# A change to a kernel

A Trainium2 kernel in Tile. Each change is traced through the code before it is run; then its result is given, and at the end why.

## The inputs

From the reference program:

~~~python
D_MODEL = 1024
BATCH = 1
SEQ = 256
DEPTH = 2
GRID_W = 64
CTX_LEN = 256
CHUNK = 128
GM_HEADS = 4
GM_HD = 64
GM_W = GM_HEADS * GM_HD
ATT_HEADS = 8
KV_HEADS = 2
HEAD_DIM = 64
Q_PER_KV = ATT_HEADS // KV_HEADS
ATT_W = ATT_HEADS * HEAD_DIM
KV_W = KV_HEADS * HEAD_DIM
WINDOW = 128
ROPE_BASE = 10000.0
SSM_HEADS = 4
SSM_HD = 64
SSM_W = SSM_HEADS * SSM_HD
SSM_GROUPS = 2
SSM_STATE = 128
BC_W = SSM_GROUPS * SSM_STATE
CONV_K = 5
XBC_W = SSM_W + 2 * BC_W
MIX_W = GM_W + ATT_W + SSM_W
IN_SIZES = (GM_W, GM_W, ATT_W, KV_W, KV_W, SSM_W, XBC_W, 2 * SSM_HEADS)
IN_W = 2 * GM_W + ATT_W + 2 * KV_W + SSM_W + XBC_W + 2 * SSM_HEADS
D_FF = 2816
N_EXPERTS = 8
TOP_K = 2
N_DENSE = (DEPTH + 1) // 2
N_MOE = DEPTH // 2
EPS = 1e-6
kernel_name = "hybrid_parallel_mixer_dit_trunk"
~~~

The reference program's inputs, by name, type and shape:

~~~text
x: float32 [1, 256, 1024]
c: float32 [1, 1024]
ctx: float32 [1, 256, 1024]
c_ctx: float32 [1024]
w_mod: float32 [2, 1024, 6144]
b_mod: float32 [2, 6144]
norm1_g: float32 [2, 1024]
norm2_g: float32 [2, 1024]
w_in: float32 [2, 1024, 2312]
w_out: float32 [2, 1024, 1024]
gm_v_g: float32 [2, 256]
gm_ws: float32 [2, 4, 128, 128]
gm_bs: float32 [2, 4, 128]
att_q_g: float32 [2, 64]
att_k_g: float32 [2, 64]
att_sink: float32 [2, 8]
ssm_conv_w: float32 [2, 5, 768]
ssm_conv_b: float32 [2, 768]
ssm_dt_bias: float32 [2, 2, 4]
ssm_a_log: float32 [2, 2, 4]
ssm_d: float32 [2, 4]
ssm_norm_g: float32 [2, 256]
ffn_w_gate: float32 [1, 1024, 2816]
ffn_w_up: float32 [1, 1024, 2816]
ffn_w_down: float32 [1, 2816, 1024]
moe_router: float32 [1, 1024, 8]
moe_w_gate: float32 [1, 8, 1024, 2816]
moe_w_up: float32 [1, 8, 1024, 2816]
moe_w_down: float32 [1, 8, 2816, 1024]
~~~

## The kernel

This version passes the check below. Parts that the changes do not touch are left out, as marked.

~~~python
import contextlib
from contextlib import ExitStack
import numpy as np
import concourse.bass as bass
import concourse.tile as tile
from concourse import mybir
F32 = mybir.dt.float32
F32R = mybir.dt.float32r
I32 = mybir.dt.int32
U32 = mybir.dt.uint32
AF = mybir.ActivationFunctionType
ALU = mybir.AluOpType
AX = mybir.AxisListType.X
PSUM = bass.MemoryType.PSUM
P = 128
D = 1024
KB = D // P
# ... lines 18 to 21 left out
NE = 8
# ... lines 23 to 27 left out
CONV_K = 5
GD = 264
# ... lines 30 to 32 left out
for _n, _w in (("ident", P), ("ones", P), ("tri_f", P), ("tri_b", P), ("block", P), ("rot", P), ("swap", P),
               ("iota", P), ("mask0", P), ("mask1", P), ("cos", LAT), ("sin", LAT)):
# ... lines 35 to 43 left out
def shape_constants():
# ... lines 45 to 65 left out
    put("iota", np.broadcast_to(i[None, :], (P, P)))
# ... lines 67 to 71 left out
    row, col = (t // 64).astype(f32), (t % 64).astype(f32)
# ... lines 73 to 82 left out
def pack(inp):
# ... lines 84 to 86 left out
    def fm(v):
        n = v.shape[-1] // P
        v = v.reshape(v.shape[:-1] + (n, P))
# ... lines 90 to 110 left out
    for n, src in (("dt_bias", "ssm_dt_bias"), ("a_log", "ssm_a_log"), ("sink", "att_sink")):
        put(n, np.broadcast_to(a[src].reshape(1, 16), (P, 16)))
# ... lines 113 to 136 left out
    mo[:, :, 2] = a["moe_w_down"][0].reshape(NE, NCH, 2, P, D).transpose(0, 1, 3, 2, 4).reshape(NE, NCH, P, 2048)
# ... lines 138 to 140 left out
class Order:
    def __init__(self):
        self.clk = 0.0
        self.chains = []
        self.seq = 0
    def spawn(self, gen, prio=5):
        self.seq += 1
        self.chains.append([prio, self.seq, self.clk, gen])
    def _step(self, c):
        try:
            c[2] = self.clk + next(c[3])
        except StopIteration:
            self.chains.remove(c)
    def poll(self):
        while True:
            ready = [c for c in self.chains if c[2] <= self.clk]
# ... lines 157 to 159 left out
    def wait(self, cond):
        self.poll()
        for _ in range(200000):
# ... lines 163 to 165 left out
            self.clk = max(self.clk, min(c[2] for c in self.chains))
# ... lines 167 to 176 left out
class Weights:
# ... lines 178 to 182 left out
        self.raw, self.hl, self.at = {}, {}, {}
    def _load(self):
        i = self.i_load
        _, src, width, _ = self.items[i]
        net = self.net
        if isinstance(src, tuple):
            _, p, c, j = src
            src = net.d["moe"][0, c, j] if p == NE - 1 else net.d["moe"][bass.ds(net.expert(p), 1), c, j].rearrange("e p f -> p (e f)")
        n = self.nload % self.nraw
        self.nload += 1
        pool, bufs = (net.wp, net.nraw) if n < net.nraw else (net.mk, net.MKRAW) if n < net.nraw + net.MKRAW else \
            (net.mp, self.nraw - net.nraw - net.MKRAW)
        t = pool.tile([P, WW if pool is net.wp else 2048], F32, tag="raw", name="wraw", bufs=bufs)
        net.nc.sync.dma_start(t[:, :width], src)
        self.raw[i] = t
        self.at[i] = net.o.clk
        self.raw_live += 1
        self.i_load += 1
    def _split(self):
        i = self.i_split
        _, _, width, split = self.items[i]
        self.i_split += 1
        if not split:
# ... lines 206 to 211 left out
        pool, bufs = (net.wp, 2) if n < 2 else (net.mp, self.nhi - 2)
        ww = WW if pool is net.wp else 2048
# ... lines 214 to 216 left out
        for h in range(n):
            cs = slice(width // n * h, width // n * (h + 1))
            nc.scalar.activation(hi[:, cs], t[:, cs], AF.Copy)
            nc.vector.tensor_tensor(lo[:, cs], t[:, cs], hi[:, cs].bitcast(F32), op=ALU.subtract)
        self.hi_live += 1
        if split > 1:
# ... lines 223 to 227 left out
    def advance(self, need=-1):
        while True:
# ... lines 230 to 235 left out
            if i < self.i_load and (not self.items[i][3] or self.hi_live < self.nhi and
                                       (i <= need or self.net.o.clk - self.at[i] > self.net.LAG[self.net.routed])):
# ... lines 238 to 259 left out
class Net:
# ... lines 261 to 265 left out
    def dump(self, name, ap, src=slice(None)):
        if name in self.dbg:
            self.nc.sync.dma_start(self.dbg[name][:, src] if src != slice(None) else self.dbg[name], ap)
    def G(self, shape=None, dt=F32, name="g"):
        return self.gp.tile(shape or [P, 512], dt, tag="g", name=name)
    def bulk(self, name):
        return self.pp.tile([P, 512], F32, tag="b", name=name, bufs=self.nb)
    def bank(self, name="ps"):
        return self.pp.tile([P, 512], F32, tag="c", name=name, bufs=self.nc_banks)
    def small(self, shape, name, dt=F32, bufs=2):
        return self.sp.tile(shape, dt, tag=name, name=name, bufs=bufs)
    def once(self, shape, name, dt=F32):
        return self.small(shape, name, dt, 1)
    def mm(self, out, l, r, start, stop):
        n = 1
        for x in r.shape[1:]:
            n *= x
        f = 1 if (l.dtype == F32R and n >= 256) else 4
        self.o.clk += f * max(n, 64) * 0.000422 + 0.002
        self.nc.tensor.matmul(out, l, r, start=start, stop=stop)
    def tp(self, out, src, n=P):
        self.o.clk += 0.11
        ident = self.c("ident")
        self.nc.tensor.transpose(out, src, ident if n == P else ident[0:n, 0:n])
    def c(self, name, a=0, b=None):
        o, w = CONSTS[name]
        return self.const[:, o + a:o + (w if b is None else b)]
    def par(self, name, a=0, b=None):
        o, w = PARAMS[name]
        return self.params[:, o + a:o + (w if b is None else b)]
# ... lines 296 to 326 left out
    def load_table(self):
        ins = getattr(self.last_act, "ins", self.last_act)
        if ins is None:
# ... lines 330 to 333 left out
    def split(self, hi, lo, src):
        self.nc.scalar.activation(hi, src, AF.Copy)
        self.nc.vector.tensor_tensor(lo, src, hi.bitcast(F32), op=ALU.subtract)
    def mods(self, l, ns):
        ps = self.bulk("modp")
        for i, n in enumerate(ns):
            if l == 0 and 0 < n < 4:
                self.o.clk += self.SU
                yield
            halves = [self.w.get(("mod", l, n, h)) for h in range(2)]
            for h in range(2):
                for g in range(4):
                    self.mm(ps[32 * g:32 * g + 32, :], self.csil[:, 2 * g + h, 6 - 2 * i:38 - 2 * i],
                            halves[h][:, 512 * g:512 * g + 512], i == 0 and h == 0, i == len(ns) - 1 and h == 1)
                    if g < 3:
                        self.o.clk -= 0.86
            self.w.done(2)
            yield
        rows = self.G(name="modrows")
        self.nc.scalar.activation(rows, ps, AF.Copy)
        self.o.spawn(self.mods_end(l, ns, rows), 1)
        yield
    def mods_end(self, l, ns, rows):
        nc = self.nc
        yield 0.8
        pt = self.bank("modt")
        for j in range(4):
            self.tp(pt[:, P * j:P * j + P], rows[:, P * j:P * j + P])
        m = self.modT[l]
        src = pt.rearrange("p (b g m) -> p b m g", b=4, g=4)
        for i, n in enumerate(ns):
            nc.vector.tensor_reduce(m[:, 4 * n:4 * n + 4, :], src[:, :, 2 * i:2 * i + 2, :], axis=AX, op=ALU.add)
        a, b = 4 * ns[0], 4 * ns[-1] + 4
        nc.vector.tensor_tensor(m[:, a:b, :], m[:, a:b, :],
                                self.par("b_mod", 48 * l + a, 48 * l + b).unsqueeze(2).to_broadcast([P, b - a, 2]), op=ALU.add)
        self.mods_done |= {(l, n) for n in ns}
    def norm(self, l, which, xready, halves=False):
        nc = self.nc
        ps = self.pp.tile([P, 512], F32, tag="n", name="ssq", bufs=1)
# ... lines 373 to 379 left out
        last = KB - 2 if halves else KB
        for k in range(last):
            yield from until(lambda: all((k, s) in xready for s in range(2)))
            if k % 2:
                sq = sums(k, 0, T)
                if halves:
# ... lines 386 to 399 left out
        def apply(ks, s, r):
            cs = slice(256 * s, 256 * s + 256)
            for k in ks:
                u = self.G(name="nu")
                nc.vector.scalar_tensor_tensor(u[:, cs], self.xT[k][:, cs], sc[:, k, s:s + 1], r, op0=ALU.mult, op1=ALU.mult)
                sh = m[:, a + k, s:s + 1]
                hi, lo = his[k][:, cs], los[k][:, cs]
                nc.scalar.activation(hi, u[:, cs], AF.Identity, bias=sh)
                if k % 2:
                    nc.scalar.activation(u[:, cs], u[:, cs], AF.Identity, bias=sh)
                    nc.gpsimd.tensor_tensor(lo, u[:, cs], hi.bitcast(F32), op=ALU.subtract)
                else:
                    nc.vector.scalar_tensor_tensor(lo, u[:, cs], sh, hi.bitcast(F32), op0=ALU.add, op1=ALU.subtract)
        if halves:
            for s in (1, 0):
# ... lines 415 to 417 left out
                if s == 1:
# ... lines 419 to 421 left out
                    r1 = self.rsqrt(ps[:, c0:c0 + 256], 1.0 / D, 256)[:, :256]
                    if mods_in():
                        sc = self.scales(l, which)
            if sc is None:
# ... lines 426 to 431 left out
            r0 = self.rsqrt(ps[:, :256], 1.0 / D, 256)[:, :256]
# ... lines 433 to 437 left out
        r = self.rsqrt(ps, 1.0 / D, T)
# ... lines 439 to 445 left out
    def scales(self, l, which):
        sc = self.small([P, KB, 2], "sc")
        gain = self.par("g1" if which == 0 else "g2", KB * l, KB * l + KB)
        self.nc.vector.scalar_tensor_tensor(sc, self.modT[l][:, 24 * which + 8:24 * which + 16, :], 1.0,
                                            gain.unsqueeze(2).to_broadcast([P, KB, 2]), op0=ALU.add, op1=ALU.mult)
# ... lines 451 to 467 left out
        ps = [self.bulk(n) for n in names]
# ... lines 469 to 475 left out
        self.ps = ps
    def mixer_fg(self, l):
# ... lines 478 to 489 left out
        o.wait(lambda: self.act is not None)
# ... lines 491 to 510 left out
    def fg_kv(self, l, act, y0):
# ... lines 512 to 514 left out
        self.nc.scalar.activation(vraw, vps, AF.Copy)
# ... lines 516 to 526 left out
    def fg_g(self, l, act, y0):
# ... lines 528 to 530 left out
        for tp in range(2):
            g = self.G(name="gv") if tp >= y0 // CTX else None
            for i in range(2):
# ... lines 534 to 537 left out
                if g is not None:
                    nc.scalar.activation(g[:, 256 * i:256 * i + 256], ps[:, :256], AF.Copy)
# ... lines 540 to 545 left out
    def fg_x(self, l, act, y0, c):
# ... lines 547 to 550 left out
        if all(t is not None for t in self.xbc):
# ... lines 552 to 558 left out
    def evac(self, name, y0):
        ts = []
        for j in range(2):
            t = self.G(name=name)
            self.nc.scalar.activation(t[:, y0:], self.ps[j][:, :T - y0], AF.Copy)
            ts.append(t)
        return ts
    def silus(self):
# ... lines 567 to 571 left out
        if sz is None:
            yield from until(lambda: self.sz is not None)
# ... lines 574 to 581 left out
    def outproj(self, l):
# ... lines 583 to 586 left out
        def split():
            for i in order:
                yield from until(lambda: self.mix[i] is not None)
                hi = self.G(dt=F32R, name="ahi")
                lo = self.G(dt=F32R, name="alo")
                self.split(hi[:, y0:], lo[:, y0:], self.mix[i][:, y0:])
                self.dump(f"mix{l}_{i}", self.mix[i][:, y0:], slice(y0, T))
                his.append(hi)
                los.append(lo)
                yield 0.1
        o.spawn(split(), 3)
        return his, los, order
    def outproj_fg(self, l, his, los, order, lat_only):
        o, y0 = self.o, self.y0
        o.wait(lambda: len(his) == 8)
        if lat_only:
            self.kax.close()
            self.mk = self.pools.enter_context(self.tc.tile_pool(name="mk", bufs=1, side="right", reuse_waits="tile"))
# ... lines 605 to 616 left out
    def residual(self, l, which, k, ps, y0, streams=(0, 1)):
# ... lines 618 to 623 left out
    def conv(self, blk, ps, c0):
# ... lines 625 to 629 left out
        nc.scalar.activation(xp[:, s0:, 2:258], ps[:, :T - c0].rearrange("p (s t) -> p s t", t=256), AF.Copy)
        acc = self.G(name="convacc")
        av = acc.rearrange("p (s t) -> p s t", t=256)[:, s0:, :]
        o = (l * 6 + blk) * CONV_K
        mid = CONV_K // 2
        nc.scalar.activation(acc[:, c0:], ps[:, :T - c0], AF.Identity, bias=self.col("conv_b", l * 6 + blk), scale=self.col("conv_w", o + mid))
        for t in (0, 1, 3, 4):
            nc.vector.scalar_tensor_tensor(av, xp[:, s0:, t:t + 256], self.col("conv_w", o + t), av, op0=ALU.mult, op1=ALU.add)
        self.xbc[blk] = acc
# ... lines 639 to 669 left out
    def make_k(self, ps):
# ... lines 671 to 681 left out
        for kv in range(2):
            a, b = slice(64 * kv, 64 * kv + 64), slice(64 - 64 * kv, P - 64 * kv)
            nc.vector.tensor_copy(kd[kv][a, :], t[a, :])
            nc.scalar.activation(kd[kv][b, :], pw[b, :], AF.Copy)
        yield 2.0
        self.k = kd
    def make_v(self, vraw):
# ... lines 689 to 693 left out
        self.nc.scalar.activation(vtok, pv, AF.Copy)
        yield 1.0
        self.v = vtok
    def attention(self, b):
        nc, l, y0 = self.nc, self.l, self.y0
        kv = b // 2
        yield from until(lambda: self.k is not None and self.v is not None and self.q[b] is not None)
        qT, kd, vtok = self.q[b], self.k[kv], self.v
        out = self.G(name="att")
        hs = slice(8 * l + 2 * b, 8 * l + 2 * b + 2)
        def scores(s, qb):
            nk = 256 if s == 0 else 512
            q = qT[:, 256 * s - y0 + P * qb:256 * s - y0 + P * qb + P]
            mx = self.small([P, 2], "mx", bufs=4)
            S = []
            for h in range(2):
# ... lines 710 to 714 left out
                nc.vector.reduce_max(mx[:, h:h + 1], ps[:, :nk], axis=AX)
                S.append(ps)
            nm = self.small([P, 2], "nm", bufs=4)
            nc.vector.scalar_tensor_tensor(nm, mx, -0.125, self.nsink[:, hs], op0=ALU.mult, op1=ALU.min)
# ... lines 719 to 732 left out
        def turned(s, qb, pr, PT):
            nk = 256 if s == 0 else 512
            for h in range(2):
                pt = self.bank("PTp")
                for j in range(nk // P):
                    self.tp(pt[:, P * j:P * j + P], pr[h][:, P * j:P * j + P])
                for j in range(nk // 256):
                    src = pt[:, 256 * j:256 * j + 256].rearrange("p (j q) -> p j q", q=P)
                    nc.scalar.activation(PT[h][j][:, :, qb, :], src, AF.Copy)
        def values(s, PT):
# ... lines 743 to 748 left out
            nc.scalar.activation(out[:, 256 * s:256 * s + 256], po[:, :256], AF.Copy)
# ... lines 750 to 765 left out
    def gmlp_v(self, act, w, t, ps):
        whi, wlo = w
        his, los = act
        ts = slice(P * t, P * t + P)
        for k in range(KB):
            ws = slice(GD * k, GD * k + GD)
            self.mm(ps[:, :GD], his[k][:, ts], whi[:, ws], k == 0, False)
            self.mm(ps[:, :GD], his[k][:, ts], wlo[:, ws], False, False)
            self.mm(ps[:, :GD], los[k][:, ts], whi[:, ws], False, k == KB - 1)
        yield
    def gmlp_norm(self, g):
# ... lines 777 to 783 left out
        nc.vector.tensor_tensor(g.rearrange("p (a b) -> p a b", b=64), g.rearrange("p (a b) -> p a b", b=64),
                                r.unsqueeze(2).to_broadcast([P, 8, 64]), op=ALU.mult)
        nc.gpsimd.tensor_tensor(g.rearrange("p (a b) -> p a b", b=256), g.rearrange("p (a b) -> p a b", b=256),
                                self.gvg.unsqueeze(1).to_broadcast([P, 2, 256]), op=ALU.mult)
    def gmlp_s(self):
        nc, y0 = self.nc, self.y0
        yield from until(lambda: self.late and self.zdone and all(t is not None for t in self.vh[y0 // CTX:]))
# ... lines 791 to 800 left out
        for b in range(2):
# ... lines 802 to 809 left out
            nc.vector.tensor_tensor(o[:, y0:].rearrange("p (t i) -> p t i", i=P), ps[:, y0:].rearrange("p (t i) -> p t i", i=P),
                                    self.gbs[:, b, :].unsqueeze(1).to_broadcast([P, nt, P]), op=ALU.add)
# ... lines 812 to 814 left out
    def ssd_dt(self, dtp):
        nc, l = self.nc, self.l
        x = self.small([P, TB, 8], "dtx")
        nc.vector.tensor_tensor(x, dtp, self.par("dt_bias", 8 * l, 8 * l + 8).unsqueeze(1).to_broadcast([P, TB, 8]), op=ALU.add)
# ... lines 819 to 835 left out
        nc.vector.tensor_tensor(da, dt, self.acoef[:, 8 * l:8 * l + 8].unsqueeze(1).to_broadcast([P, TB, 8]), op=ALU.mult)
        yield 6.5
        ps = self.bank("acp")
# ... lines 839 to 853 left out
    def ssd(self):
        nc, l, y0 = self.nc, self.l, self.y0
        xbc = self.xbc
        yield from until(lambda: self.dtv is not None and self.late)
# ... lines 858 to 860 left out
        for lst, src in ((xt, 0), (bt, 2)):
            for pair in range(2):
                pt = self.bank("tok")
                for t in range(2):
                    for j in range(2):
                        tb = 2 * pair + t
                        self.tp(pt[:, 256 * t + P * j:256 * t + P * j + P], xbc[src + j][:, P * tb:P * tb + P])
                g = self.G(name="tokm")
                (nc.vector.tensor_copy(g, pt) if src else nc.scalar.activation(g, pt, AF.Copy))
# ... lines 870 to 872 left out
        def scaled(src, coef, tb, d, name):
            o = self.ka.tile([P, 256], F32, tag=name, name=name, bufs=3)
            nc.gpsimd.tensor_tensor(o.rearrange("p (h e) -> p h e", e=64), tok(src, tb).rearrange("p (h e) -> p h e", e=64),
                                    coef[:, tb, 4 * d:4 * d + 4].unsqueeze(2).to_broadcast([P, 4, 64]), op=ALU.mult)
# ... lines 877 to 879 left out
        for i in range(4):
# ... lines 881 to 887 left out
            for d in range(2):
# ... lines 889 to 893 left out
                if prev[d] is None:
                    nc.vector.tensor_copy(S, ps[:, :256])
                else:
                    nc.vector.tensor_tensor(S.rearrange("p (h e) -> p h e", e=64), prev[d].rearrange("p (h e) -> p h e", e=64),
                                            eal[:, tb, 4 * d:4 * d + 4].unsqueeze(2).to_broadcast([P, 4, 64]), op=ALU.mult)
# ... lines 899 to 901 left out
        for tb in range(y0 // P, TB):
            ts = slice(P * tb, P * tb + P)
# ... lines 904 to 908 left out
            for d in range(2):
                tri = self.c("tri_b" if d else "tri_f")
                pa = self.bank("acB")
                for h in range(4):
                    self.mm(pa[:, P * h:P * h + P], da[:, tb, 4 * d + h:4 * d + h + 1].to_broadcast([P, P]), tri, True, True)
                gm = self.ka.tile([P, 2, P], F32, tag="gmask", name="gmask", bufs=2)
                nc.vector.tensor_tensor(gm, pg[:, :256].rearrange("p (g i) -> p g i", i=P), tri.unsqueeze(1).to_broadcast([P, 2, P]), op=ALU.mult)
# ... lines 916 to 921 left out
                nc.gpsimd.tensor_tensor(M.rearrange("p (g h i) -> p g h i", g=2, h=2), seg.rearrange("p (g h i) -> p g h i", g=2, h=2),
                                        gm.unsqueeze(2).to_broadcast([P, 2, 2, P]), op=ALU.mult)
# ... lines 924 to 926 left out
                if S is not None:
                    ce = self.G(name="ce")
                    self.act_fn(ce, pa, AF.Exp)
                    for g in range(2):
                        v = ce[:, 256 * g:256 * g + 256].rearrange("p (h i) -> p h i", i=P)
                        nc.vector.tensor_tensor(v, v, xbc[4 + g][:, ts].unsqueeze(1).to_broadcast([P, 2, P]), op=ALU.mult)
                    terms.append((S, ce))
            yield 8.0
            py = self.bank("y")
            for b in range(2):
                for i, (a, m) in enumerate(terms):
                    for h in (2 * b, 2 * b + 1):
                        self.mm(py[64 * (h % 2):64 * (h % 2) + 64, P * b:P * b + P], a[:, 64 * h:64 * h + 64], m[:, P * h:P * h + P],
                                i == 0, i == len(terms) - 1)
            for b in range(2):
                nc.vector.scalar_tensor_tensor(ysb[b][:, ts], xbc[b][:, ts], self.col("ssm_d", 2 * l + b), py[:, P * b:P * b + P],
# ... lines 943 to 945 left out
    def ssd_gate(self):
        nc, l, y0 = self.nc, self.l, self.y0
        n = T - y0
        yield from until(lambda: self.ysb is not None and self.zdone)
# ... lines 950 to 957 left out
        ps = self.bank("gss")
# ... lines 959 to 966 left out
    def ffn_up(self, fs, act, mids, cuts=((0, T),)):
        ws, ps = [], []
        for f in fs:
            ws.append(self.w.get(("fgu", f)))
            ps.append((self.bulk("fg"), self.bulk("fu")))
        for a, b in cuts:
            last = b == cuts[-1][1]
            groups = [[i] for i in range(len(fs))] if last else [list(range(len(fs)))]
            for grp in groups:
                yield from self.project([(ps[i][j][:, a:b], ws[i], lambda t, k, j=j: t[:, D * j + P * k:D * j + P * k + P], a, b - a)
# ... lines 977 to 980 left out
    def ffn_mid(self, pg, pu, mids):
# ... lines 982 to 985 left out
        self.split(hi, lo, s)
# ... lines 987 to 1000 left out
    ORDER = ("kv q0 x0 x2 q1 m g m x1 u m m m z m m m".split(), "q0 x0 g x1 m x2 kv z q1 m m u m m".split())
# ... lines 1002 to 1018 left out
    def plan(self):
# ... lines 1020 to 1023 left out
        def win(l):
            n = self.mods_seq()[1] + self.MODS_C if l else 4
            for x in self.ORDER[l]:
# ... lines 1027 to 1029 left out
                elif x == "g":
# ... lines 1031 to 1064 left out
        for p, c in self.chunks():
            for i in range(2):
                it.append((("gu", p, c, i), ("moe", p, c, i), 2048, self.wide(p) + (p == 0)))
            if len(late) == self.DLAG:
                it.append(late.pop(0))
            late.append((("dn", p, c), ("moe", p, c, 2), 2048, self.wide(p) + (p == 0)))
        it += late
        return it
    def phase_a(self):
        o = self.o
        o.fg(self.mods(0, [0, 1, 2, 3]))
        for l in range(2):
# ... lines 1077 to 1088 left out
            o.wait(lambda: self.act is not None)
            act, mids = self.act, []
            seq, n1 = self.mods_seq()
            for g, (fs, nf) in enumerate(((range(9), 8), (range(9, 17), 8), (range(17, 22), 6))):
                for f in fs:
                    if f == 0:
                        o.fg(self.ffn_up((0, 1), act, mids, ((CTX, T), (0, CTX))))
                    elif f > 1:
# ... lines 1097 to 1100 left out
                if g == 2:
                    o.spawn(self.norm(1, 0, self.xready, halves=True), 1)
# ... lines 1103 to 1111 left out
    def latent_norm(self, l, xready):
        nc = self.nc
        ps = self.pp.tile([P, 512], F32, tag="n", name="ssq", bufs=1)
# ... lines 1115 to 1118 left out
        for k in range(KB):
            self.mm(rt[0][:, NE:2 * NE], shift[:, k, 1:2].to_broadcast([P, P]), self.wr[:, k, :], k == 0, k == KB - 1)
        b, rc = self.once([P, 2, NE], "mm1"), self.once([P, 2], "dv")
        nc.vector.tensor_copy(b[:, 0, :], rt[0][:, NE:2 * NE])
        nc.vector.tensor_tensor(self.wr, self.wr, sc[:, :, 1:2].to_broadcast([P, KB, NE]), op=ALU.mult)
# ... lines 1124 to 1131 left out
        r = self.rsqrt(ps[:, :LAT], 1.0 / D, LAT)
# ... lines 1133 to 1140 left out
        self.hr = [self.mk.tile([P, D], F32, name=f"hr{t}") for t in range(2)]
        for t in range(2):
            nc.scalar.activation(self.hr[t], self.acc[:, t, :], AF.Copy, scale=rc[:, t:t + 1])
        self.logits = L
    def route(self):
# ... lines 1146 to 1166 left out
        for i, o in enumerate((o1, o2)):
            nc.vector.tensor_tensor(o, self.c("iota", 0, NE).unsqueeze(1).to_broadcast([P, 2, NE]),
                                    mf[:, :, i:i + 1].to_broadcast([P, 2, NE]), op=ALU.is_equal)
# ... lines 1170 to 1174 left out
        both = self.mask.rearrange("p t e -> p (t e)")
        self.mm(pc[:, 0:2 * NE], self.c("tri_f"), both, True, True)
        self.mm(pc[:, 2 * NE:4 * NE], self.c("ones"), both, True, True)
        pos, mm1 = self.once([P, 2, NE], "pose"), self.once([P, 2, NE], "mm1")
        nc.vector.tensor_scalar(mm1, self.mask, 1000.0, -1001.0, op0=ALU.mult, op1=ALU.add)
        nc.vector.tensor_tensor(pos, pc[:, :2 * NE].rearrange("p (t e) -> p t e", e=NE), mm1, op=ALU.add)
        nc.vector.tensor_tensor(pos[:, 1, :], pos[:, 1, :], pc[:, 2 * NE:3 * NE], op=ALU.add)
        self.pos0 = pos
        tot, cnt, key, top = (self.once([P, NE], n) for n in ("tot", "cnt", "key", "top"))
        ti = self.once([P, NE], "ti", U32)
        i8 = self.c("iota", 0, NE)
        nc.vector.tensor_copy(tot, pc[:, 2 * NE:3 * NE])
        nc.vector.tensor_tensor(cnt, tot, pc[:, 3 * NE:4 * NE], op=ALU.add)
        nc.vector.scalar_tensor_tensor(key, cnt, float(NE), i8, op0=ALU.mult, op1=ALU.subtract)
        nc.vector.memset(key[:, 0:1], -100.0)
        nc.vector.max(top, key)
        nc.vector.max_index(ti, top, key)
        ex = self.once([P, NE], "ex")
        nc.vector.tensor_copy(ex, ti)
        self.regs = self.once([1, 2 * NE + 1], "regs", I32)
        nc.vector.tensor_copy(self.regs[:, 0:NE], ex[0:1, :])
        self.routed = True
        eq = self.once([P, NE, NE], "eq")
        sq = [P, NE, NE]
        nc.vector.tensor_tensor(eq, ex.unsqueeze(2).to_broadcast(sq), i8.unsqueeze(1).to_broadcast(sq), op=ALU.is_equal)
        def places(src, name):
            d = self.once([P, 2, NE + 1], name, F32)
            h = self.once([P, 2, NE, NE], "plh")
            for t in range(2):
                nc.vector.tensor_tensor(h[:, t], src[:, t, :].unsqueeze(1).to_broadcast(sq), eq, op=ALU.mult)
            nc.vector.tensor_reduce(d[:, :, 0:NE], h, axis=AX, op=ALU.add)
            return d
        self.pos = places(pos, "pos")
        nc.vector.tensor_scalar(self.pos[:, :, NE:NE + 1], self.pos[:, :, 0:1], -float(P), None, op0=ALU.add)
        self.gate = places(self.gatee, "gate")
        nc.vector.tensor_copy(self.gate[:, :, NE:NE + 1], self.gate[:, :, 0:1])
        caps, cap, h = self.once([P, NE], "caps"), self.once([P, NE], "cap"), self.once([P, NE, NE], "caph")
        for p in range(NE):
            nc.gpsimd.memset(caps[:, p:p + 1], float(self.CAPS[p]))
        nc.vector.tensor_tensor(h, eq.rearrange("p r e -> p e r"), caps.unsqueeze(1).to_broadcast(sq), op=ALU.mult)
        nc.vector.tensor_reduce(cap, h, axis=AX, op=ALU.add)
        self.pos2 = self.once([P, 2, NE], "pos2", F32)
        nc.vector.tensor_tensor(self.pos2, pos, cap.unsqueeze(1).to_broadcast([P, 2, NE]), op=ALU.subtract)
        nc.vector.tensor_tensor(cap, cnt, cap, op=ALU.subtract)
        nc.vector.tensor_scalar(cap, cap, 0.0, None, op0=ALU.max)
        most = self.once([P, 1], "most")
        nc.vector.reduce_max(most, cap, axis=AX)
        nc.vector.tensor_copy(self.regs[:, NE:2 * NE], cap[0:1, :])
        nc.vector.tensor_copy(self.regs[:, 2 * NE:], most[0:1, :])
    def prelude(self, l):
        nc = self.nc
        self.accset = False
        self.mod5row = self.mk.tile([P, D], F32, name="mod5row")
        self.acc = self.mk.tile([P, 2, D], F32, name="acc")
        for q in range(2):
            yield from until(lambda: (l, 10 + q) in self.mods_done)
            pt = self.bank("m5")
            for j in range(4):
                self.mm(pt[:, P * j:P * j + P], self.modT[l][:, 40 + 4 * q + j, 1:2].to_broadcast([P, P]), self.c("ident"), True, True)
            nc.scalar.activation(self.mod5row[:, 512 * q:512 * q + 512], pt, AF.Copy)
        for q in range(2):
            yield from until(lambda: all((4 * q + j, 1) in self.xready for j in range(4)))
            yield 1.5
            for t in range(2):
                pt = self.bank("xT")
                for j in range(4):
                    self.tp(pt[:, P * j:P * j + P], self.xT[4 * q + j][:, CTX + P * t:CTX + P * t + P])
                nc.scalar.activation(self.acc[:, t, 512 * q:512 * q + 512], pt, AF.Copy)
        self.accset = True
    def expert(self, p):
        if p not in self.ex_reg:
            self.ex_reg[p] = self.nc.values_load(self.regs[:, p:p + 1], engines=[mybir.EngineType.SP], min_val=0, max_val=NE - 1)
        return self.ex_reg[p]
    def gather(self, g):
        nc = self.nc
        places = self.GROUPS[g]
        m = len(places)
        wide = m == 1
        oh = [self.mp.tile([P, 4, P], F32, tag="oh", name="oh", bufs=2) for _ in range(2)]
        for i, p in enumerate(places):
            for t in range(2):
# ... lines 1256 to 1262 stand in the diff
            x = self.mp.tile([P, 2, KB, P], F32R, tag="xw", name="xw", bufs=2)
        else:
            x = self.mp.tile([P, m, KB, 64], F32, name="xs", bufs=1)
        n = P if wide else 64 * m
        nk = 512 // n
        for k in range(0, KB, nk):
            ps = self.bank("xe")
            for j in range(nk):
                for t in range(2):
                    self.mm(ps[:, n * j:n * j + n].rearrange("p (i s) -> p i s", i=m), self.hr[t][:, P * (k + j):P * (k + j) + P],
                            oh[t][:, 0:m, 0:n // m], t == 0, t == 1)
            src = ps.rearrange("p (j i s) -> p i j s", j=nk, i=m)
            h = self.mp.tile([P, nk, P], F32, tag="xsum", name="h", bufs=self.YB) if wide else None
            for j in range(nk):
                sc, sh = self.hs[k + j]
                nc.scalar.activation(h[:, j, :] if wide else x[:, :, k + j, :], src[:, 0, j, :] if wide else src[:, :, j, :], AF.Identity,
                                     scale=sc, bias=sh)
            if wide:
                self.split(x[:, 0, k:k + nk, :], x[:, 1, k:k + nk, :], h)
            yield 1.0
        for i, p in enumerate(places):
            self.xe[p] = (x[:, 0], x[:, 1]) if wide else x[:, i]
        for i, p in enumerate(places):
            pt = self.bank("ohT")
            for t in range(2):
                self.tp(pt[:, P * t:P * t + P], oh[t][:, i, :])
            self.ohT[p] = self.mp.tile([P, 2, P], F32R, tag="ohT", name="ohT", bufs=NE + 1)
            nc.scalar.activation(self.ohT[p].rearrange("p a b -> p (a b)"), pt[:, :256], AF.Copy)
    SU = 4.0
    YB = 1
    NRAW, MKRAW = 4, 5
# ... lines 1294 to 1300 stand in the diff
        small = [(p, c) for p in (4, 5, 6) for c in range(NCH)]
        seq, done = [], 0
        for p, m in self.MIX:
            for c in range(NCH):
                seq.append((p, c))
                seq += small[done + m * c // NCH:done + m * (c + 1) // NCH]
            done += m
        seq += small[done:]
        assert len(seq) == NE * NCH
# ... lines 1310 to 1331 stand in the diff
    def experts(self):
        nc, o = self.nc, self.o
        self.xe, self.ohT, self.py = {}, {}, {}
        self.finishing = False
        self.ndone = 0
        self.mod5n = self.mp.tile([P, 512], F32, name="mod5n", bufs=1)
        for n in range(2):
            nc.scalar.activation(self.mod5n[64 * n:64 * n + 64, :], self.mod5row[64 * n:64 * n + 64, 512 * n:512 * n + 512], AF.Copy)
        o.spawn(self.gather(0), 2)
        o.wait(lambda: 7 in self.xe)
        late = []
        for p, c in self.chunks():
            o.wait(lambda: p in self.xe)
            x = self.xe[p]
            if (p, c) in self.AHEAD:
                o.spawn(self.gather(self.AHEAD[p, c]), 2)
            ps = self.pp.tile([P, 512], F32, tag="gu", name="gu", bufs=2)
            px = self.pp.tile([P, 512], F32, tag="gu", name="gux", bufs=2) if p == 0 else None
            for i in range(2):
                w = self.w.get(("gu", p, c, i))
                for kk in range(4):
                    k = 4 * i + kk
# ... lines 1354 to 1365 stand in the diff
            if self.wide(p):
                s = self.mp.tile([P, 256], F32, tag="sil", name="sil", bufs=2)
# ... lines 1368 to 1376 stand in the diff
            mh = ml = mx = None
            if s is not None:
                pt = self.bank("mT")
                for j in range(2):
                    self.tp(pt[:, P * j:P * j + P], s[:, P * j:P * j + P])
                mh = self.mp.tile([P, 256], F32R, tag="mh", name="mh", bufs=self.DLAG + 1)
# ... lines 1383 to 1389 stand in the diff
    def down(self, p, c, mh, ml, mx):
        nc = self.nc
        a, z = c == 0, c == NCH - 1
        if a and self.wide(p):
            self.py[p] = [self.pp.tile([P, 512], F32, tag="py", name="py", bufs=2) for _ in range(2)]
        if a and mx is not None:
            self.py[p if mh is None else NE] = self.pp.tile([P, 512], F32, tag="pys" if mh is None else "pyx", name="pys", bufs=1)
        w = self.w.get(("dn", p, c))
# ... lines 1398 to 1404 stand in the diff
            for i, (u, v) in enumerate(((mh, w[0]), (ml, w[0]), (mh, w[1]))):
                for n in range(2):
                    ws = slice(D * j + 512 * n, D * j + 512 * n + 512)
                    self.mm(self.py[p][n], u[:, js], v[:, ws], a and j == 0 and i == 0, z and j == 1 and i == 2)
        self.w.done()
        if z:
            self.o.spawn(self.finishes(p), 1)
    def finishes(self, p):
        yield from until(lambda: not self.finishing)
        self.finishing = True
        for q in (p, NE) if p == 0 else (p,):
            yield from self.finish(q)
# ... lines 1417 to 1442 stand in the diff
                yield 1.0
        self.ndone += 1
    def overflow(self):
        nc, tc = self.nc, self.tc
        rv = nc.values_load(self.regs[:, 2 * NE:2 * NE + 1], min_val=0, max_val=LAT)
        with tc.If(rv > 0):
            with tc.For_i(0, NE, 1) as e:
                more = nc.values_load(self.regs[:, bass.ds(e + NE, 1)], min_val=0, max_val=LAT)
                with tc.If(more > 0):
                    self.overflow_of(e)
            for t in range(2):
                nc.sync.dma_start(self.out[P * t:P * t + P, :], self.acc[:, t, :])
    def overflow_of(self, e):
        nc, hr = self.nc, self.hr
        pe = self.small([P, 2], "ope")
        ge = self.small([P, 2], "oge")
        for t in range(2):
            nc.vector.tensor_copy(pe[:, t:t + 1], self.pos2[:, t, bass.ds(e, 1)])
            nc.vector.tensor_copy(ge[:, t:t + 1], self.gatee[:, t, bass.ds(e, 1)])
        oh = self.mp.tile([P, 2, P], F32, tag="ooh", name="ooh", bufs=1)
        for t in range(2):
            nc.vector.tensor_scalar(oh[:, t, :], self.c("iota"), pe[:, t:t + 1], None, op0=ALU.is_equal)
        pt = self.bank("oohT")
        for t in range(2):
            nc.tensor.transpose(pt[:, P * t:P * t + P], oh[:, t, :], self.c("ident"))
        ohT = self.mp.tile([P, 2, P], F32, tag="oohT", name="oohT", bufs=1)
        nc.vector.tensor_copy(ohT.rearrange("p a b -> p (a b)"), pt[:, :256])
        xe = self.mp.tile([P, KB, P], F32, tag="oxe", name="oxe", bufs=1)
        for q in range(2):
            ps = self.bank("oxp")
            for j in range(4):
                k = 4 * q + j
                for t in range(2):
                    self.mm(ps[:, P * j:P * j + P], hr[t][:, P * k:P * k + P], oh[:, t, :], t == 0, t == 1)
            for j in range(4):
                sc, sh = self.hs[4 * q + j]
                nc.scalar.activation(xe[:, 4 * q + j, :], ps[:, P * j:P * j + P], AF.Identity, scale=sc, bias=sh)
        py = [self.pp.tile([P, 512], F32, tag="py", name="py", bufs=2) for _ in range(2)]
        for c in range(NCH):
            w = []
            for i in range(3):
                t_ = self.wp.tile([P, WW], F32, tag="raw", name="wraw", bufs=self.nraw)
                nc.sync.dma_start(t_[:, 0:2048], self.d["moe"][bass.ds(e, 1), c, i].rearrange("e p f -> p (e f)"))
                w.append(t_)
            ps = self.bank("ogu")
            for k in range(KB):
                self.mm(ps, xe[:, k, :], w[k // 4][:, 512 * (k % 4):512 * (k % 4) + 512], k == 0, k == KB - 1)
            s = self.mp.tile([P, 256], F32, tag="sil", name="sil", bufs=3)
            self.act_fn(s, ps[:, :256], AF.Silu)
            nc.vector.tensor_tensor(s, s, ps[:, 256:], op=ALU.mult)
            pt2 = self.bank("omT")
            for j in range(2):
                nc.tensor.transpose(pt2[:, P * j:P * j + P], s[:, P * j:P * j + P], self.c("ident"))
            m = self.mp.tile([P, 256], F32, tag="om", name="om", bufs=1)
            nc.scalar.activation(m, pt2[:, :256], AF.Copy)
            for j in range(2):
                for n in range(2):
                    self.mm(py[n], m[:, P * j:P * j + P], w[2][:, D * j + 512 * n:D * j + 512 * n + 512],
                            c == 0 and j == 0, c == NCH - 1 and j == 1)
        y = self.mp.tile([P, D], F32, tag="y", name="y", bufs=1)
        for n in range(2):
            cs = slice(512 * n, 512 * n + 512)
            nc.vector.tensor_tensor(y[:, cs], py[n], self.mod5row[:, cs], op=ALU.mult)
        for t in range(2):
            for n in range(2):
                cs = slice(512 * n, 512 * n + 512)
                pz = self.bank("osc")
                self.mm(pz, ohT[:, t, :], y[:, cs], True, True)
                nc.vector.scalar_tensor_tensor(self.acc[:, t, cs], pz, ge[:, t:t + 1], self.acc[:, t, cs],
                                               op0=ALU.mult, op1=ALU.add)
    ng = 33
    MSA, MSB = "", ""
    def ordered(self, engines):
        E = mybir.EngineType
        m = dict(p=E.PE, d=E.DVE, a=E.Activation, g=E.Pool, s=E.SP)
        return self.tc.manual_schedule(engines={m[x] for x in engines}) if engines else contextlib.nullcontext()
    def run(self):
        tc, nc, d = self.tc, self.nc, self.d
        self.nraw, self.nhi = self.NRAW, 2
        self.mods_done = set()
# ... lines 1523 to 1526 left out
        with tc.tile_pool(name="keep", bufs=1) as keep, ExitStack() as self.pools, ExitStack() as self.kax, tc.tile_pool(name="sm", bufs=2) as self.sp, \
# ... lines 1528 to 1561 left out
            with tc.tile_pool(name="psB", bufs=2, space=PSUM, reuse_waits="tile") as self.pp, \
                    tc.tile_pool(name="mp", bufs=2, reuse_waits="tile") as self.mp:
# ... lines 1564 to 1569 left out
            with tc.tile_pool(name="psC", bufs=2, space=PSUM) as self.pp, tc.tile_pool(name="ov", bufs=1) as self.mp:
# ... lines 1571 to 1573 left out
def kernel(**inputs):
# ... lines 1575 to 1578 left out
    for name, a in pack(inputs).items():
        arrays[f"in_{name}_dram"] = a
        aps[name] = nc.dram_tensor(f"in_{name}_dram", a.shape, mybir.dt.from_np(a.dtype), kind="ExternalInput").ap()
    out = nc.dram_tensor("out_0_dram", (LAT, D), F32, kind="ExternalOutput").ap()
# ... lines 1583 to 1585 left out
    return r.results[0]["out_0_dram"].reshape(1, LAT, D)
~~~

## The check

Each version is built for the chip and then run in the instruction-level simulator with its race detector on. The run must end, and the outputs must be finite and agree with the reference within bounds. A version can fail by a data race, a semaphore race, a deadlock, NaN or inf, wrong values, a read of memory that it has not written, or a refusal by the build. The simulator fills memory that was never written with NaN and refuses most reads of bytes that still belong to an earlier tile. Tile gives a tile its slot at its first write; tiles of one tag take their slots in the order in which the code first writes them, while other ready work may be reordered; a deadlock over slots is found when the kernel is built.

## Change 1, to the kernel above

~~~diff
--- before.py
+++ after.py
@@ -1256,7 +1256,8 @@
                 if wide:
                     o, io = oh[t][:, i, :], self.c("iota")
                 else:
-                    o, io = oh[t][:, i, :].rearrange("p (a b) -> p a b", a=2), self.c("iota", 0, 64).unsqueeze(1).to_broadcast([P, 2, 64])
+                    n = 32 if p == NE else 64
+                    o, io = oh[t][:, i, :].rearrange("p (a b) -> p a b", b=n), self.c("iota", 0, n).unsqueeze(1).to_broadcast([P, P // n, n])
                 nc.vector.tensor_scalar(o, io, self.pos0[:, t, 0:1] if p == NE - 1 else self.pos[:, t, p:p + 1], None, op0=ALU.is_equal)
         yield 1.5
         if wide:
@@ -1294,7 +1295,7 @@
     DLAG = 1
     MIX = ((7, 2), (1, 6), (2, 0), (3, 0), (0, 13))
     RAW_B, HL_B, LAG, NS = 9, 2, (6.0, 20.0), 2
-    CAPS = (192, 128, 128, 128, 64, 64, 64, 128)
+    CAPS = (160, 128, 128, 128, 64, 64, 64, 128)
     GROUPS = ((7,), (4, 5, 6, NE), (1,), (2,), (3,), (0,))
     AHEAD = {(7, 3): 1, (7, 8): 2, (1, 3): 3, (2, 1): 4, (3, 0): 5}
     def chunks(self):
@@ -1310,22 +1311,27 @@
         return seq
     def wide(self, p):
         return self.CAPS[p] != 64
-    def halves(self, ps, x, w, ws, a, z):
-        n = (ws.stop - ws.start) // 2
-        for g in range(2):
-            self.mm(ps[64 * g:64 * g + 64, :n], x, w[:, ws.start + n * g:ws.start + n * g + n], a, z)
-        self.o.clk -= 4 * n * 0.000422
-    def narrow_mid(self, ps):
-        v = self.mp.tile([P, 256], F32, tag="mid", name="mid", bufs=2)
-        self.nc.scalar.activation(v, ps[:, :256], AF.Copy)
+    def tiled(self, ps, x, w, ws, a, z):
+        m = x.shape[-1]
+        n = (ws.stop - ws.start) * m // P
+        for g in range(P // m):
+            self.mm(ps[m * g:m * g + m, :n], x, w[:, ws.start + n * g:ws.start + n * g + n], a, z)
+            if g:
+                self.o.clk -= 4 * n * 0.000422
+    def narrow_mid(self, ps, m):
+        v = self.mp.tile([P, 4 * m], F32, tag=f"mid{m}", name="mid", bufs=2)
+        self.nc.scalar.activation(v, ps[:, :4 * m], AF.Copy)
         return v
-    def narrow_T(self, v):
+    def narrow_T(self, v, m):
         nc = self.nc
         pt = self.bank("mTx")
-        for j in range(2):
+        for j in range(m // 32):
             self.tp(pt[:, P * j:P * j + P], v[:, P * j:P * j + P])
-        src = pt[:, :256].rearrange("p (j g s) -> p j g s", j=2, g=2)
-        s = self.mp.tile([P, 2, 64], F32, tag="silx", name="silx", bufs=self.DLAG + 2)
+        if m == 32:
+            src = pt[:, :P].rearrange("p (g j s) -> p j g s", j=2, g=2)
+        else:
+            src = pt[:, :256].rearrange("p (j g s) -> p j g s", j=2, g=2)
+        s = self.mp.tile([P, 2, m], F32, tag=f"silx{m}", name="silx", bufs=self.DLAG + 2)
         self.act_fn(s, src[:, :, 0, :], AF.Silu)
         nc.vector.tensor_tensor(s, s, src[:, :, 1, :], op=ALU.mult)
         return s
@@ -1354,12 +1360,12 @@
                     ws = slice(512 * kk, 512 * kk + 512)
                     a, z = k == 0, k == KB - 1
                     if not self.wide(p):
-                        self.halves(ps, x[:, k, :], w, ws, a, z)
+                        self.tiled(ps, x[:, k, :], w, ws, a, z)
                         continue
                     for j, (u, v) in enumerate(((x[0], w[0]), (x[1], w[0]), (x[0], w[1]))):
                         self.mm(ps, u[:, k, :], v[:, ws], a and j == 0, z and j == 2)
                     if px is not None:
-                        self.halves(px, self.xe[NE][:, k, :], w[2], ws, a, z)
+                        self.tiled(px, self.xe[NE][:, k, 0:32], w[2], ws, a, z)
                 self.w.done()
                 yield
             s = sx = None
@@ -1368,9 +1374,9 @@
                 self.act_fn(s, ps[:, :256], AF.Silu)
                 nc.vector.tensor_tensor(s, s, ps[:, 256:], op=ALU.mult)
                 if px is not None:
-                    sx = self.narrow_mid(px)
+                    sx = self.narrow_mid(px, 32)
             else:
-                sx = self.narrow_mid(ps)
+                sx = self.narrow_mid(ps, 64)
             if len(late) == self.DLAG:
                 self.down(*late.pop(0))
                 yield
@@ -1383,7 +1389,7 @@
                 ml = self.mp.tile([P, 256], F32R, tag="ml", name="ml", bufs=self.DLAG + 1)
                 self.split(mh, ml, pt[:, :256])
             if sx is not None:
-                mx = self.narrow_T(sx)
+                mx = self.narrow_T(sx, 32 if p == 0 else 64)
             late.append((p, c, mh, ml, mx))
         for x in late:
             self.down(*x)
@@ -1398,7 +1404,7 @@
         for j in range(2):
             js = slice(P * j, P * j + P)
             if mx is not None:
-                self.halves(self.py[p if mh is None else NE], mx[:, j, :], w if mh is None else w[2], slice(D * j, D * j + D),
+                self.tiled(self.py[p if mh is None else NE], mx[:, j, :], w if mh is None else w[2], slice(D * j, D * j + D),
                             a and j == 0, z and j == 1)
             if mh is None:
                 continue
@@ -1417,26 +1423,32 @@
         self.finishing = False
     def finish(self, p):
         nc = self.nc
-        wide = p < NE and self.wide(p)
+        m = 32 if p == NE else 64 if self.CAPS[p] == 64 else P
+        parts = P // m
+        w = 512 if m > 32 else 256
         ys = []
-        for n in range(2 if wide else 1):
+        for n in range(2 if m == P else 1):
             yh, yl = (self.mp.tile([P, 512], F32R, tag=nm, name=nm, bufs=2) for nm in ("yh", "yl"))
             y = self.mp.tile([P, 512], F32, tag="xsum", name="y", bufs=self.YB)
-            if wide:
+            if m == P:
                 nc.vector.tensor_tensor(y, self.py[p][n], self.mod5row[:, 512 * n:512 * n + 512], op=ALU.mult)
+            elif m == 64:
+                nc.vector.tensor_tensor(y, self.py[p], self.mod5n, op=ALU.mult)
             else:
-                nc.vector.tensor_tensor(y, self.py[p], self.mod5n, op=ALU.mult)
-            self.split(yh, yl, y)
+                for g in range(parts):
+                    rows = slice(m * g, m * g + m)
+                    nc.vector.tensor_tensor(y[rows, :w], self.py[p][rows, :w], self.mod5row[rows, w * g:w * g + w], op=ALU.mult)
+            self.split(yh[:, :w], yl[:, :w], y[:, :w])
             ys.append((yh, yl))
         yield 3.0
-        for n in range(2):
-            cs = slice(512 * n, 512 * n + 512)
-            rows = slice(0, P) if wide else slice(64 * n, 64 * n + 64)
+        for g in range(D // w):
+            cs = slice(w * g, w * g + w)
+            rows = slice(m * g, m * g + m) if parts > 1 else slice(0, P)
             for t in range(2):
                 pz = self.bank("sc")
                 for i in range(2):
-                    self.mm(pz, self.ohT[p][rows, t, :], ys[n if wide else 0][i][rows], i == 0, i == 1)
-                nc.vector.scalar_tensor_tensor(self.acc[:, t, cs], pz, self.gate[:, t, p:p + 1], self.acc[:, t, cs],
+                    self.mm(pz[:, :w], self.ohT[p][rows, t, :], ys[g if m == P else 0][i][rows, :w], i == 0, i == 1)
+                nc.vector.scalar_tensor_tensor(self.acc[:, t, cs], pz[:, :w], self.gate[:, t, p:p + 1], self.acc[:, t, cs],
                                                op0=ALU.mult, op1=ALU.add)
                 if self.ndone == NE:
                     nc.sync.dma_start(self.out[P * t:P * t + P, cs], self.acc[:, t, cs])
~~~

### Trace

1. The hunks, in order.
- `gather`: the one-hot `oh[t][:, i, :]` for place `NE` becomes four copies of a 32-wide `iota` compare. Other narrow places keep two copies of 64.
- `CAPS[0]` goes from 192 to 160. It feeds `caps`, `pos2`, `regs` and `overflow`.
- `halves` becomes `tiled`, with `P // m` column tiles into `ps`. `narrow_mid` and `narrow_T` take `m`, with tags `mid32`/`mid64` and `silx32`/`silx64`, and PSUM tag "c".
- `experts`: `tiled` on `ps`, and on `px` with `self.xe[NE][:, k, 0:32]`.
- `narrow_mid(px, 32)`, `narrow_mid(ps, 64)`.
- `narrow_T(sx, 32 if p == 0 else 64)`.
- `down`: `tiled` into `self.py[NE]` (tag "pyx") or `self.py[p]` ("pys").
- `finish`: `m`, `parts`, `w`. Four VectorE multiplies into `y` for `NE`, a narrowed split, and `D // w` scatter groups into `pz`.

2. One-hot. For `p == NE`, `o` is [128, 4, 32] and `io` is `iota[0:32]` broadcast to [128, 4, 32]. All 128 columns of `oh[t][:, 3, :]` are written. `self.pos[:, t, NE]` is place 0's position minus 128, so column c is 1 where that value equals c mod 32. Positions 128..159 match.

3. Gathering x. Group (4, 5, 6, NE) has m = 4, n = 256, and the matmul reads `oh[t][:, 0:m, 0:n // m]`, columns 0..63. For `NE` these are slots 0..31 twice. So `xs[:, 3, k, 0:32]` holds the slots and 32:64 a duplicate. All of it is written, and `[:, k, 0:32]` picks the first copy. `ohT[NE]` is the transpose, so partition r carries slot r mod 32.

4. Capacity. Place 0 handles positions 0..127 wide and 128..159 narrow, 160 in all, which agrees with `CAPS[0]`. `pos2 = pos - cap` gives position 160 the overflow index 0. A count is at most 256, so at most 96 tokens overflow, within the 128 columns of `iota`. `wide(0)` stays true as 160 != 64. If the overflow branch now runs, it reads `hr`, `hs`, `gatee`, `mod5row` and `acc`. `hr`, `mod5row` and `acc` come from pool `mk`. The lines that define `hs` and `gatee` and close the pools are left out.

5. `tiled` for gate/up, m = 32. `ws` spans 512, so n = 512·32/128 = 128. g = 0 writes `px[0:32, :128]` from weight columns 0..127. g = 3 writes `px[96:128, :128]` from columns 384..511. The Trainium skill, "PSUM — Partial Sum Buffer", states that a first matmul clears the written-bits of the bank only on the quadrants it writes, and that groups in different quadrants are independent. Each g owns one quadrant, with start at k = 0 and stop at k = 7, so no group clears another. The same page allows different column tiles into one bank; all four use rows 0..127, a single row tile. `mods` already writes `ps[32 * g:32 * g + 32, :]` for g up to 3, and the output start 96 is quadrant-aligned. For m = 64, n = 256 and two tiles reproduce `halves`.

6. `narrow_mid(px, 32)` copies `ps[:, :128]`, exactly the region step 5 wrote on all 128 partitions. For m = 64 it copies 256 columns as before.

7. `narrow_T` for m = 32. One transpose gives `pt[f, 32·G + s]`, with G the quadrant. The wide path reads gate from `ps[:, :256]` and up from `ps[:, 256:]`, so G = 0, 1 are gate blocks j = 0, 1 and G = 2, 3 are up blocks j = 0, 1. Hence G = 2g + j, which is the pattern `"p (g j s)"`. With column 70: g = 1, j = 0, s = 6, quadrant 2, up feature f of block 0. That is right. `s` is [128, 2, 32], and the multiply has one PSUM input.

8. `down`, m = 32. `mx[:, j, :]` is [128, 32] and the slice spans 1024, so n = 256. Quadrant g of `pyx` receives output columns 256g..256g+255 in columns 0..255. Start is c = 0, j = 0, and stop is the last c with j = 1. Columns 256..511 of `pyx` are never written. `finish` reads `self.py[p][rows, :w]` with w = 256, so they are never read.

9. `finish(NE)` multiplies. For g = 0..3, `y`, `py` and `mod5row` all start at partition 0, 32, 64 or 96 and span 32. There is one SBUF input and one PSUM input, so no pair of SBUF inputs sits in different quadrants. `mod5row` is a broadcast row, written over all 1024 columns in `prelude`. Together the four writes fill `y[:, :256]`, which is all that `split` reads. It writes `yh[:, :256]` and `yl[:, :256]`, and the matmuls read `[rows, :w]` only.

10. Scatter for `NE`. g runs 0..3 and `rows` is 0:32, 32:64, 64:96, 96:128. Both operands start at the same partition, K = 32, and the output has 128 partitions by 256 columns. The Trainium skill, "TensorE: Matmul & The Clock Gate", gives 0/32/64/96 as the tile positions, taken from the operands' start partition, and recommends slicing both at 32i:32i+32 for small K. Row position 96 is therefore legal. The page's remark on quadrant 3 concerns the column group of an XBUS. Float32r operands in a 32-row tile are new, and no printed rule forbids them. The builder's own matmul checks are not printed.

11. Row tiles and banks. Could two row tiles write one bank? Each (g, t) takes a fresh `pz = self.bank("sc")`, and both matmuls into it use the same `rows`. A slot is reused only after the VectorE read of the earlier `pz`, which itself follows that tile's matmuls. The hazard is closed by the per-trip allocation.

12. Values. `ohT[NE][32g + s, t, token]` is 1 for the token in slot s, and `y[32g + s, :256]` is that slot's output for columns 256g onward. `cs` matches, and the four groups cover 0..1023. For m = 64: parts = 2, w = 512, rows 0:64 and 64:128, `ys[0]`. For m = 128: `ys[g]`, all rows. Both equal the old code. The output DMA under `ndone == NE` uses `cs` and covers every column in either width. Place 0 is last in `MIX` and finishes as (0, NE), so `finish(NE)` can be the one that stores, in four slices of 256 per t.

13. Space. The tags split in two. `mid64` is 1024 B × 2 and `silx64` is 512 B × 3, as before. `mid32` adds 512 B × 2 and `silx32` adds 256 B × 3, 1792 B per partition in all. The total for `mp` cannot be formed from the printed lines. `silx32` has at most two tiles live under `DLAG = 1` with three slots, and `mid32` is consumed in its own trip, so no slot cycle arises.

14. Weighing. No printed line gives a race, an unwritten read or a wrong index. The riskiest new access is the float32r scatter matmul on rows 96:128. It is closed by `rows = slice(m * g, m * g + m)` on both operands and by the fresh `pz`. Remaining risks, in order: a build refusal of that row tile or of the extra 1792 B, then the overflow branch if a count exceeds 160. The forecast is a pass.

Verdict before the run: it passes the check (chance of passing: 66 in 100).

### Result

The version passed the check.

## Why change 1 passed

A near version failed with a data race:

~~~text
PsumBankConflict: PSUM bank conflict (core 0): PE WRITE(sc_13137) and the earlier PE WRITE(sc_13137) both use PSUM bank 1, partitions 0-31, and nothing orders them: the earlier instruction is PE instruction #7217 and engine PE is only synchronized with PE instructions through #7213. PSUM collision: two Tensor Engine matmuls from different row tiles (stationary operands at SBUF partitions 0 and 32, tiling mode 32x128) write the same PSUM bank quadrant (partitions 0-127 and 0-127) without ordering. The PE array runs different row tiles of one tiling mode concurrently; on trn2 this is NRT error 1004 (PSUM_COLLISION) at 4 or more fp32 columns per matmul and silently wrong sums at 1-2 columns.
[cut]
~~~

From that version to this one:

~~~diff
--- before.py
+++ after.py
@@ -1442,14 +1442,12 @@
             ys.append((yh, yl))
         yield 3.0
-        for n in range(2):
-            cs = slice(512 * n, 512 * n + 512)
+        for g in range(D // w):
+            cs = slice(w * g, w * g + w)
+            rows = slice(m * g, m * g + m) if parts > 1 else slice(0, P)
             for t in range(2):
                 pz = self.bank("sc")
-                for c in range(0, 512, w):
-                    g = (512 * n + c) // w
-                    rows = slice(m * g, m * g + m) if parts > 1 else slice(0, P)
-                    for i in range(2):
-                        self.mm(pz[:, c:c + w], self.ohT[p][rows, t, :], ys[n if m == P else 0][i][rows, :w], i == 0, i == 1)
-                nc.vector.scalar_tensor_tensor(self.acc[:, t, cs], pz, self.gate[:, t, p:p + 1], self.acc[:, t, cs],
+                for i in range(2):
+                    self.mm(pz[:, :w], self.ohT[p][rows, t, :], ys[g if m == P else 0][i][rows, :w], i == 0, i == 1)
+                nc.vector.scalar_tensor_tensor(self.acc[:, t, cs], pz[:, :w], self.gate[:, t, p:p + 1], self.acc[:, t, cs],
                                                op0=ALU.mult, op1=ALU.add)
                 if self.ndone == NE:
~~~

The weakest place is the scatter in `finish(NE)`. With m = 32 and w = 256, the four groups g = 0..3 read `self.ohT[p][rows, t, :]` and `ys[...][i][rows, :w]` from partitions 0, 32, 64 and 96. These are four row tiles, and each writes all 128 partitions of its output.

The rule stands in the message and in the Trainium skill, "PSUM — Partial Sum Buffer": different row tiles cannot write one bank at the same time, and software must order them.

Here `pz = self.bank("sc")` is taken inside `for g in range(D // w)` and `for t in range(2)`, after `rows` is fixed. Each of the 8 tiles therefore receives two matmuls of one row tile.

The near version set `rows` inside `for c in range(0, 512, w)`, under one `pz`. For n = 0, c = 0 gives g = 0 and c = 256 gives g = 1: partitions 0 and 32, the pair the message names, both writing `sc_13137` in bank 1. Disjoint columns `pz[:, c:c + w]` do not help, because the conflict is per bank and quadrant. For w = 512 that loop has one trip, so only `NE` was exposed. The message gives error 1004 on trn2; a chip run of either version: not run.

The trace in hindsight. Step 11 decided it: a fresh `pz` per (g, t), with the same `rows` for both matmuls, is what the near version lacked. One sentence of step 12 is false: `finish(NE)` is not the call that stores. Place 0 is last in `MIX`, but `MIX` interleaves only 2 + 6 + 13 = 21 of the 33 chunks in `small` (three places, `NCH` = 2816 / 256 = 11), and `seq += small[done:]` puts the other 12, the last chunk of place 5 and all of place 6, after place 0. `finish(NE)` therefore runs before `ndone` reaches `NE`, and the store falls to a place with m = 64, in two slices of 512 per t. The error does not touch the result. The other steps hold.

Step 4 rested on left-out lines for `hs`, `gatee` and the pools; whether the overflow branch executed is not shown. Step 10 rested on unprinted matmul checks, and step 13 could not form the `mp` total. The pass settles both for the build: float32r operands on rows 96:128 were accepted, and the added 1792 B per partition (512 × 2 + 256 × 3) fit. Behaviour of that row tile on a chip: not run.

To carry over. When a change slices matmul operands at different start partitions (0, 32, 64, 96), check that each PSUM tile allocation receives matmuls of one row slice only, or that those of different row slices in one tiling mode write different quadrants or are ordered. Disjoint columns of one bank do not separate row tiles.
